# A change to a kernel

A Trainium2 kernel in Tile for eight cores. Each change is traced through the code before it is run; then its result is given, and at the end why.

## The inputs

From the reference program:

~~~python
D_MODEL = 1024
BATCH = 1
SEQ = 1024
DEPTH = 2
ALPHA = (2 * DEPTH) ** 0.25
BETA = (8 * DEPTH) ** -0.25
N_EVEN = (DEPTH + 1) // 2
N_ODD = DEPTH // 2
CHUNK = 128
A_WIDTH = D_MODEL // 2
A_GROUPS = 4
A_GROUP_DIM = A_WIDTH // A_GROUPS
B_HEADS = 8
B_KV_HEADS = 2
B_HEAD_DIM = (D_MODEL // 2) // B_HEADS
CMP_STRIDE = 16
CMP_BLOCK = 2 * CMP_STRIDE
SEL_BLOCK = 64
N_SELECT = 16
WINDOW = 512
Q_BLOCK = 128
N_BUCKETS = 32
MAX_DISTANCE = 1024
CONV_WIDTH = 31
FFN_HIDDEN = ((8 * D_MODEL // 3 + 255) // 256) * 256
PROJ_WIDTH = 2 * A_WIDTH + B_HEADS * B_HEAD_DIM + 6 * B_KV_HEADS * B_HEAD_DIM + 3 * B_HEADS
NEG_INF = -1e30
FORCE = 1e9
kernel_name = "hybrid_gmlp_nsa_conformer_deepnorm"
~~~

The reference program's inputs, by name, type and shape, before any split over the cores:

~~~text
x: bfloat16 [1, 1024, 1024]
rel_bias: bfloat16 [32, 8]
hyb_w_in: bfloat16 [1, 1024, 2328]
hyb_w_out: bfloat16 [1, 1024, 1024]
gmlp_ln_g: bfloat16 [1, 512]
gmlp_ln_b: bfloat16 [1, 512]
gmlp_w_s: bfloat16 [1, 4, 128, 128]
gmlp_b_s: bfloat16 [1, 4, 128]
cmp_pe_k: bfloat16 [1, 32, 64]
cmp_w1_k: bfloat16 [1, 2048, 64]
cmp_w2_k: bfloat16 [1, 64, 64]
cmp_pe_v: bfloat16 [1, 32, 64]
cmp_w1_v: bfloat16 [1, 2048, 64]
cmp_w2_v: bfloat16 [1, 64, 64]
conv_w_in: bfloat16 [1, 1024, 2048]
conv_b_in: bfloat16 [1, 2048]
conv_dw_w: bfloat16 [1, 31, 1024]
conv_dw_b: bfloat16 [1, 1024]
conv_ln_g: bfloat16 [1, 1024]
conv_ln_b: bfloat16 [1, 1024]
conv_w_out: bfloat16 [1, 1024, 1024]
conv_b_out: bfloat16 [1, 1024]
ffn_w_gate: bfloat16 [2, 1024, 2816]
ffn_w_up: bfloat16 [2, 1024, 2816]
ffn_w_down: bfloat16 [2, 2816, 1024]
norm_mix_g: bfloat16 [2, 1024]
norm_mix_b: bfloat16 [2, 1024]
norm_ffn_g: bfloat16 [2, 1024]
norm_ffn_b: bfloat16 [2, 1024]
~~~

## The kernel

This version passes the check below. Lines that stand in the diff are not repeated here, as marked.

~~~python
import numpy as np
import ml_dtypes
import concourse.bass as bass
import concourse.tile as tile
from concourse import mybir
from concourse.masks import make_identity
AF = mybir.ActivationFunctionType
ALU = mybir.AluOpType
AX = mybir.AxisListType
BF = mybir.dt.bfloat16
F32 = mybir.dt.float32
P = 128
D = 1024
T = 1024
HID = 2816
ALPHA = 4 ** 0.25
EPS = 1e-5
MASK = -1e30
FLOOR = -1e29
BUCKET_START = [0, 1, 2, 3, 4, 5, 6, 7, 8, 9, 10, 11, 12, 13, 14, 15, 16, 21, 27, 35, 46, 59, 77, 99,
                128, 166, 216, 280, 363, 470, 609, 790]
WIN = 512
L_S = 1151
L_W = 767
L_C = 2016
OFF_G, OFF_W, OFF_C = 0, L_S, L_S + L_W
L_ALL = 8 * 512
def input_shard_spec():
    return {"rel_bias": (None, ("core_a", "core_b", "hbm"))}
def _one_hot():
    starts = np.array(BUCKET_START)
    oh = np.zeros((33, L_ALL), np.float32)
    def put(off, dists, limit=None):
        for n, d in enumerate(dists):
            if d < 0 or (limit is not None and d >= limit):
                oh[32, off + n] = 1.0
            else:
                oh[np.searchsorted(starts, d, side="right") - 1, off + n] = 1.0
    put(OFF_G, 1023 - np.arange(L_S))
    put(OFF_W, 639 - np.arange(L_W), WIN)
    put(OFF_C, 992 - np.arange(L_C))
    return oh.astype(ml_dtypes.bfloat16)
def kernel(tc, ins, outs):
# ... lines 44 to 50 stand in the diff
    oh_dram = nc.inline_tensor(_one_hot(), name="bucket_onehot")
    gtab = nc.dram_tensor("gtab", [8, 512], BF)
    const = tc.alloc_tile_pool(name="const", bufs=1)
    ring = tc.alloc_tile_pool(name="ring", bufs=9)
# ... lines 55 to 61 stand in the diff
        t = ring.tile([P, kt, n], BF, name="wt", tag="wt")
        d = nc.sync.dma_start(t[:], src)
        for h in hold:
            tc.add_manual_dep(d.ins, h.name, sync_dep, reason="leave the queues to the exchange")
        hold.clear()
        if len(w_dmas) >= depth:
# ... lines 68 to 73 stand in the diff
    nc.vector.tensor_scalar(ident_a[:], ident[:], ALPHA, None, ALU.mult)
    flip = const.tile([P, P], BF, name="flip")
# ... lines 76 to 83 stand in the diff
    nc.gpsimd.memset(mhalf[:], -0.5)
    def rsqrt_to(out, var):
        tmp = work.tile([P, 1], F32, name="rs_tmp")
        nc.vector.tensor_scalar(tmp[:], var, EPS, None, ALU.add)
        nc.gpsimd.tensor_tensor(out, tmp[:], mhalf[:], ALU.pow)
# ... lines 89 to 117 stand in the diff
    rows = {}
    n_rows = 0
    for nm, ap in [("gmlp_b_s", ins["gmlp_b_s"][0])] + [
            (f"{nm}{layer}", ins[nm][layer].rearrange("(k p) -> k p", p=P))
            for nm, layer in (("norm_mix_g", 0), ("norm_mix_b", 0), ("norm_ffn_g", 0), ("norm_ffn_b", 0), ("conv_ln_g", 0),
                              ("conv_ln_b", 0), ("norm_mix_g", 1), ("norm_mix_b", 1))]:
        rows[nm] = n_rows
        nc.gpsimd.dma_start(prm[n_rows:n_rows + ap.shape[0], :], ap)
        n_rows += ap.shape[0]
    dwr = [const.tile([124, P], BF, name=f"dwr{i}") for i in range(2)]
# ... lines 128 to 156 stand in the diff
                src = ps[:, q * P:(q + 1) * P].rearrange("p (g d) -> p g d", g=2).unsqueeze(2).broadcast_to([P, 2, 4, 64])
                if q % 2:
                    nc.vector.tensor_copy(dst, src)
                else:
# ... lines 161 to 175 stand in the diff
        v = [list(p) for p in a.ap]
        v[0] = [step, parts]
        return bass.AP(tensor=a.tensor, offset=a.offset, ap=v)
    tab_s = att.tile([P, T], BF, name="tab_s")
    tab_w = att.tile([P, 640], BF, name="tab_w")
    tab_c = att.tile([63, T], BF, name="tab_c")
# ... lines 182 to 259 stand in the diff
            zf = z[:].rearrange("p a b -> p (a b)")
            off = (7 - i) * P if nm == "s" else (5 - n) * P
            for lo in range(0, n * P, 512):
                w = min(512, n * P - lo)
                ps = psA.tile([P, 512], F32, name="psa", tag="a")
# ... lines 265 to 391 stand in the diff
    psY = tc.alloc_tile_pool(name="psY", bufs=1, space=bass.MemoryType.PSUM)
    lat = tc.alloc_tile_pool(name="lat", bufs=1)
    def new_y():
        return [psY.tile([P, 512], F32, name=f"y{h}", tag=f"y{h}") for h in range(2)]
    def residual(y, xTt):
        for k in range(8):
            nc.tensor.matmul(y[k // 4][:, k % 4 * P:k % 4 * P + P], xTt[:, k, :], ident_a[:], start=(k % 4 == 0), stop=False)
    def ln_stats(y):
        st = work.tile([P, 2, 6], F32, name="st2")
        mv = work.tile([P, 2], F32, name="mv")
        rs = work.tile([P, 1], F32, name="rs")
        for h in range(2):
            nc.vector.bn_stats(st[:, h, :], y[h][:])
        nc.vector.bn_aggr(mv[:], st[:])
        rsqrt_to(rs[:], mv[:, 1:2])
        return mv, rs
    def ln_T(y, g_row, b_row, func=None):
        mv, rs = ln_stats(y)
        nmr = work.tile([P, 1], F32, name="nmr")
        nc.vector.scalar_tensor_tensor(nmr[:], mv[:, 0:1], -1.0, rs[:], ALU.mult, ALU.mult)
        xn = [lat.tile([P, 512], F32, name=f"xn{h}", tag=f"xn{h}") for h in range(2)]
        xt = lat.tile([P, 8, P], BF, name="xt", tag="xt", bufs=2)
        nc.vector.tensor_scalar(xn[0][:], y[0][:], mv[:, 0:1], rs[:], ALU.subtract, ALU.mult)
        nc.scalar.activation(xn[1][:], y[1][:], AF.Identity, bias=nmr[:], scale=rs[:])
        g0, b0 = rows[g_row], rows[b_row]
        for h in range(2):
            pt = psT.tile([P, 4, P], F32, name="ptf", tag="t")
            for k in range(4):
                nc.tensor.transpose(pt[:, k, :], xn[h][:, k * P:(k + 1) * P], identf[:])
            for k in range(4 * h, 4 * h + 4):
                g, b = prmT[:, g0 + k:g0 + k + 1], prmT[:, b0 + k:b0 + k + 1]
                if func is not None and h == 0:
                    nc.scalar.activation(xt[:, k, :], pt[:, k % 4, :], func, bias=b, scale=g)
                elif func is not None:
                    nc.vector.tensor_scalar(xn[0][:, k % 4 * P:k % 4 * P + P], pt[:, k % 4, :], g, b, ALU.mult, ALU.add)
                elif k % 2 == 0:
                    nc.vector.tensor_scalar(xt[:, k, :], pt[:, k % 4, :], g, b, ALU.mult, ALU.add)
                else:
                    nc.scalar.activation(xt[:, k, :], pt[:, k % 4, :], AF.Identity, bias=b, scale=g)
            if func is not None and h == 1:
                nc.scalar.activation(xt[:, 4:8, :], xn[0][:].rearrange("p (k t) -> p k t", t=P), func)
        return xt
    def ffn(xt, layer, y, side=None):
        wd_src = ins["ffn_w_down"][layer].rearrange("(k p) n -> p k n", p=P)
        def down(c, hT, wd, kts):
            last = c == len(chunks) - 1
            for h, q in [(h, q) for h in range(2) for q in range(kts)] if last else [(h, q) for q in range(kts) for h in range(2)]:
                nc.tensor.matmul(y[h][:], hT[:, q, :], wd[:, q, h * 512:(h + 1) * 512],
                                 start=False, stop=(last and q == kts - 1))
        pend = None
        for c, (lo, n) in enumerate(chunks):
            kts = n // P
            if c == 1 and layer == 0:
                hold.append(arrived.ins)
            wg = wtile(cols("ffn_w_gate", layer, lo, n), 8, n)
            wu = wtile(cols("ffn_w_up", layer, lo, n), 8, n)
            wd = wtile(wd_src[:, c * 4:c * 4 + kts, :], kts, D)
            pg = psA.tile([P, 512], F32, name="psa", tag="a")
            pu = psA.tile([P, 512], F32, name="psa", tag="a")
            for ps, w in ((pg, wg), (pu, wu)):
                for q in range(kts):
                    for k in range(8):
                        nc.tensor.matmul(ps[:, q * P:(q + 1) * P], w[:, k, q * P:(q + 1) * P], xt[:, k, :], start=(k == 0),
                                         stop=(k == 7))
            if c == 0:
                residual(y, xt)
# ... lines 458 to 467 stand in the diff
        down(*pend)
# ... lines 469 to 474 stand in the diff
    x1 = ln_T(y, "norm_mix_g0", "norm_mix_b0")
    cv = tc.alloc_tile_pool(name="cv", bufs=1)
# ... lines 477 to 492 stand in the diff
    w_ci = [wtile(cols("conv_w_in", 0, c * 512, 512), 8, 512) for c in (2, 0, 3, 1)]
    w_co = [wtile(cols("conv_w_out", 0, c * 512, 512), 8, 512) for c in range(2)]
    hp = cv.tile([P, 8, 160], BF, name="hp")
    acc = [cv.tile([P, P], F32, name=f"acc{n}") for n in range(2)]
    accb = [cv.tile([P, P], BF, name=f"accb{n}") for n in range(2)]
    yc = new_y()
    for c in range(2):
        c4 = slice(4 * c, 4 * c + 4)
        pg = psA.tile([P, 4, P], F32, name="psa", tag="a")
# ... lines 502 to 508 stand in the diff
        nc.scalar.activation(th[:], pg[:], AF.Tanh, scale=0.5)
        nc.vector.scalar_tensor_tensor(hp[:, c4, 32:160], th[:], 1.0, pa[:], ALU.add, ALU.mult)
        hsend = cv.tile([P, 4, 30], BF, name=f"hsend{c}")
        nc.vector.tensor_copy(hsend[:], hp[:, c4, 130:160])
        halo = cv.tile([P, 9, 4, 30], BF, name=f"halo{c}")
        nc.gpsimd.memset(halo[:, 0], 0.0)
        hflat = halo[:].rearrange("p r k t -> p r (k t)")[:, 1:9, :]
        with tc.collective(replica_groups=groups, shared_outs=[hflat], sems=1) as cc:
            (recv,) = cc.sems
            inc = cc.remote_dma_broadcast_einops(hflat, hsend[:].rearrange("p k t -> p (k t)"), remote_sem=recv,
                                                 repeat="R p f -> S p R f")
            cc.wait_inc(recv, inc, acquire=[hflat])
        hc = nc.gpsimd.tensor_copy(hp[:, c4, 2:32], halo[:, bass.ds(pid, 1), :, :].rearrange("p o k t -> p (o k) t"))
    hold.append(hc.ins)
    shares = [(0, range(0, 31)), (1, range(0, 14))]
    for n, (ct, taps) in enumerate(shares):
        for tp in taps:
            h_, w_ = hp[:, ct, 2 + tp:130 + tp], dwT[:, tp, ct:ct + 1]
            if tp == taps[0]:
                nc.vector.tensor_scalar(acc[n][:], h_, w_, None, ALU.mult)
# ... lines 529 to 535 stand in the diff
            nc.tensor.matmul(yc[ct // 4][:, ct % 4 * P:ct % 4 * P + P], hp[:, ct, 2 + tp:130 + tp], diag[ct][:, tp, :], start=False,
                             stop=(ct == 7 and tp == 30))
    for n, (ct, _) in enumerate(shares):
        nc.tensor.matmul(yc[0][:, ct * P:(ct + 1) * P], accb[n][:], ident[:], start=False, stop=(n == 1))
    sT = ln_T(yc, "conv_ln_g0", "conv_ln_b0", AF.Silu)
# ... lines 541 to 547 stand in the diff
            nc.tensor.matmul(y[h][:], sT[:, k, :], w_co[h][:, k, :], start=False, stop=(k == 7))
    x3 = ln_T(y, "norm_mix_g1", "norm_mix_b1")
    cv.release()
    fin = tc.alloc_tile_pool(name="fin", bufs=1)
    gbf = fin.tile([P, 2, D], BF, name="gbf")
    y = new_y()
    ffn(x3, 1, y)
    for j, nm in enumerate(("norm_ffn_g", "norm_ffn_b")):
        nc.sync.dma_start(gbf[:, j, :], ins[nm][1:2, :].broadcast_to([P, D]))
    mv, rs = ln_stats(y)
    zf = fin.tile([P, D], F32, name="zf")
    mine = fin.tile([P, D], BF, name="mine")
    every = fin.tile([P, 8, D], BF, name="every")
    for h in range(2):
        hs = slice(h * 512, h * 512 + 512)
        nc.vector.scalar_tensor_tensor(zf[:, hs], y[h][:], mv[:, 0:1], gbf[:, 0, hs], ALU.subtract, ALU.mult)
        nc.vector.scalar_tensor_tensor(mine[:, hs], zf[:, hs], rs[:], gbf[:, 1, hs], ALU.mult, ALU.add)
    with tc.collective(replica_groups=groups, shared_outs=[every[:]], sems=1) as cc:
        (recv,) = cc.sems
        inc = cc.remote_dma_broadcast_einops(every[:], mine[:], remote_sem=recv, repeat="R p f -> S p R f")
        cc.wait_inc(recv, inc, acquire=[every[:]])
    nc.sync.dma_start(outs[0][0].rearrange("(r p) f -> p r f", p=P), every[:])
    order.__exit__(None, None, None)
    for pl in (fin, lat, psY, psT, psA, work, ring, const):
        pl.release()
~~~

## The check

Each version is built for the chip and then run in the instruction-level simulator with its race detector on. The run must end, and the outputs must be finite and agree with the reference within bounds. A version can fail by a data race, a semaphore race, a deadlock, NaN or inf, wrong values, a read of memory that it has not written, or a refusal by the build. The simulator fills memory that was never written with NaN and refuses most reads of bytes that still belong to an earlier tile. Tile gives a tile its slot at its first write; tiles of one tag take their slots in the order in which the code first writes them, while other ready work may be reordered; a deadlock over slots is found when the kernel is built.

## Change 1, to the kernel above

~~~diff
--- before.py
+++ after.py
@@ -44,7 +44,7 @@
     nc = tc.nc
     groups = [list(range(8))]
     pid = nc.partition_id()
-    order = tc.manual_schedule(engines={mybir.EngineType.SP})
+    order = tc.manual_schedule()
     order.__enter__()
     x = ins["x"][0]
     w_in = ins["hyb_w_in"][0]
@@ -55,7 +55,6 @@
     work = tc.alloc_tile_pool(name="work", bufs=2)
     psA = tc.alloc_tile_pool(name="psA", bufs=4, space=bass.MemoryType.PSUM)
     psT = tc.alloc_tile_pool(name="psT", bufs=2, space=bass.MemoryType.PSUM)
-    after_dep = mybir.DependencyInfo(mybir.DependencyClass.NoSync, mybir.DependencyReason.SCHED_ONLY)
     sync_dep = mybir.DependencyInfo(mybir.DependencyClass.Sync, mybir.DependencyReason.DATA)
     w_dmas, hold = [], []
     def wtile(src, kt, n, depth=3):
@@ -68,6 +67,8 @@
             tc.add_manual_dep(d.ins, w_dmas[-depth].ins.name, sync_dep, reason="bounded prefetch depth")
         w_dmas.append(d)
         return t
+    ones = const.tile([P, 512], BF, name="ones")
+    nc.vector.memset(ones[:], 1.0)
     ident = const.tile([P, P], BF, name="ident")
     make_identity(nc, ident[:])
     ident_a = const.tile([P, P], BF, name="ident_a")
@@ -76,8 +77,6 @@
     nc.gpsimd.memset(flip[:], 0.0)
     nc.gpsimd.affine_select(out=flip[:], in_=flip[:], pattern=[[1, P]], compare_op=ALU.not_equal, fill=1.0, base=-127,
                             channel_multiplier=1)
-    ones = const.tile([P, P], BF, name="ones")
-    nc.vector.memset(ones[:], 1.0)
     identf = const.tile([P, P], F32, name="identf")
     nc.vector.tensor_copy(identf[:], ident[:])
     mhalf = const.tile([P, 1], F32, name="mhalf")
@@ -89,29 +88,38 @@
     att = tc.alloc_tile_pool(name="att", bufs=1)
     psS = tc.alloc_tile_pool(name="psS", bufs=2, space=bass.MemoryType.PSUM)
     w_in_k = w_in.rearrange("(k p) n -> p k n", p=P)
+    def cols(name, layer, lo, n):
+        return ins[name][layer].rearrange("(k p) n -> p k n", p=P)[:, :, lo:lo + n]
+    def keep_warm(n):
+        ps = psA.tile([P, 512], F32, name="psa", tag="a")
+        for _ in range(n):
+            nc.tensor.matmul(ps[:], ones[:, 0:P], ones[:], start=True, stop=True)
     xo = att.tile([P, D], BF, name="xo")
     nc.sync.dma_start(xo[:], x[bass.ds(pid * P, P), :])
-    w_qkv = [wtile(w_in_k[:, :, lo:lo + n], 8, n) for lo, n in ((1024, 512), (1536, 512))]
+    w_qkv = [wtile(w_in_k[:, :, 1024:1536], 8, 512)]
     early = tc.alloc_tile_pool(name="early", bufs=1)
     oh = early.tile([33, L_ALL], BF, name="oh")
     nc.sync.dma_start(oh[:], oh_dram[:, :])
     tbl = att.tile([33, 1], BF, name="tbl")
     nc.vector.memset(tbl[32:33, :], MASK)
     nc.sync.dma_start(tbl[0:32, :], ins["rel_bias"][:, :])
-    w_qkv.append(wtile(w_in_k[:, :, 2048:2328], 8, 280))
-    def cols(name, layer, lo, n):
-        return ins[name][layer].rearrange("(k p) n -> p k n", p=P)[:, :, lo:lo + n]
-    w_uv = [None, None]
-    w_uv[1] = wtile(w_in_k[:, :, 512:1024], 8, 512)
-    w2 = att.tile([P, 64], BF, name="w2")
-    nc.gpsimd.dma_start(w2[0:64, :], ins["cmp_w2_k"][0])
-    nc.gpsimd.dma_start(w2[64:128, :], ins["cmp_w2_v"][0])
+    w_qkv += [wtile(w_in_k[:, :, lo:lo + n], 8, n) for lo, n in ((1536, 512), (2048, 280))]
+    K_S, K_W, K_C, V_C, Q_, V_S, V_W, G_, BLK = 0, 64, 128, 192, 256, 320, 385, 450, 456
+    send = att.tile([P, 8, BLK], BF, name="send")
+    rcv = att.tile([P, 8, BLK], BF, name="rcv")
+    q_s = att.tile([P, T], BF, name="q_s")
+    q_w = att.tile([P, T], BF, name="q_w")
+    kcT = att.tile([P, 63], BF, name="kcT")
+    v_c = att.tile([63, 65], BF, name="v_c")
+    nc.gpsimd.memset(send[:, :, V_S + 64:V_S + 65], 1.0)
+    nc.gpsimd.memset(send[:, :, V_W + 64:BLK], 1.0)
+    nc.gpsimd.memset(q_s[64:128, :], 0.0)
+    nc.gpsimd.memset(q_w[0:64, :], 0.0)
+    nc.gpsimd.memset(kcT[64:128, :], 0.0)
+    nc.gpsimd.memset(v_c[:, 64:65], 1.0)
     pe = att.tile([32, 2, 64], BF, name="pe")
     nc.gpsimd.dma_start(pe[:, 0, :], ins["cmp_pe_k"][0])
     nc.gpsimd.dma_start(pe[:, 1, :], ins["cmp_pe_v"][0])
-    gln = att.tile([P, 2, 512], BF, name="gln")
-    nc.gpsimd.dma_start(gln[:, 0, :], ins["gmlp_ln_g"][0:1, :].broadcast_to([P, 512]))
-    nc.gpsimd.dma_start(gln[:, 1, :], ins["gmlp_ln_b"][0:1, :].broadcast_to([P, 512]))
     wsn = att.tile([P, 4, P], BF, name="wsn")
     nc.gpsimd.dma_start(wsn[:], ins["gmlp_w_s"][0].rearrange("g t s -> t g s"))
     prm = const.tile([72, P], BF, name="prm")
@@ -128,29 +136,32 @@
     dw_rows = ins["conv_dw_w"][0].rearrange("t (k p) -> (t k) p", p=P)
     for i in range(2):
         nc.gpsimd.dma_start(dwr[i][:], dw_rows[i * 124:(i + 1) * 124, :])
-    brow = const.tile([P, 4 * D], BF, name="brow")
-    nc.gpsimd.memset(brow[:], 0.0)
-    for j, (nm, n) in enumerate((("conv_b_in", 2 * D), ("conv_b_out", D), ("conv_dw_b", D))):
-        o = (0, 2 * D, 3 * D)[j]
-        nc.gpsimd.dma_start(brow[0:1, o:o + n], ins[nm][:, :])
+    w2 = att.tile([P, 64], BF, name="w2")
+    nc.gpsimd.dma_start(w2[0:64, :], ins["cmp_w2_k"][0])
+    nc.gpsimd.dma_start(w2[64:128, :], ins["cmp_w2_v"][0])
     def transpose_into(dst, src, n):
         pt = psT.tile([P, 8, P], BF, name="pst", tag="t")
         for k in range(n):
             nc.tensor.transpose(pt[:, k, :], src[:, k * P:(k + 1) * P], ident[:])
         return nc.vector.tensor_copy(dst, pt[:, 0:n, :])
     xoT = const.tile([P, 8, P], BF, name="xoT")
+    keep_warm(6)
     transpose_into(xoT[:], xo, 8)
-    K_S, K_W, K_C, V_C, Q_, V_S, V_W, G_, BLK = 0, 64, 128, 192, 256, 320, 385, 450, 456
-    send = att.tile([P, 8, BLK], BF, name="send")
-    rcv = att.tile([P, 8, BLK], BF, name="rcv")
-    nc.gpsimd.memset(send[:, :, V_S + 64:V_S + 65], 1.0)
-    nc.gpsimd.memset(send[:, :, V_W + 64:BLK], 1.0)
+    keep_warm(4)
+    gs = [att.tile([P, 512], BF, name=f"gs{b}") for b in range(2)]
     for c, n in ((0, 512), (1, 512), (2, 280)):
         ps = psA.tile([P, 512], F32, name="psa", tag="a")
         for k in range(8):
             nc.tensor.matmul(ps[:, 0:n], xoT[:, k, :], w_qkv[c][:, k, :], start=(k == 0), stop=(k == 7))
         if c == 0:
             nc.vector.tensor_scalar(send[:, :, Q_:Q_ + 64], ps[:].rearrange("p (s d) -> p s d", s=8), 0.125, None, ALU.mult)
+            for b in range(2):
+                ps = psA.tile([P, 512], F32, name="psa", tag="a")
+                for r in range(4):
+                    cc_ = b * 4 + r
+                    nc.tensor.matmul(ps[32 * r:32 * r + 32, :], tbl[:].broadcast_to([33, 32]), oh[:, cc_ * 512:(cc_ + 1) * 512],
+                                     start=True, stop=True, tile_position=(0, 32 * r))
+                (nc.scalar.copy if b else nc.vector.tensor_copy)(gs[b][:], ps[:])
         else:
             for q, off in enumerate((K_C, V_C, K_S, V_S) if c == 1 else (K_W, V_W)):
                 dst = send[:, :, off:off + 64].rearrange("p (g s) d -> p g s d", g=2)
@@ -161,15 +172,15 @@
                     nc.scalar.copy(dst, src)
         if c == 2:
             nc.vector.tensor_copy(send[:, :, G_:G_ + 3], ps[:, 256:280].rearrange("p (s d) -> p s d", s=8))
+    with tc.collective(replica_groups=groups, shared_outs=[rcv[:]], sems=1) as cc:
+        (recv,) = cc.sems
+        inc = cc.remote_dma_broadcast_einops(rcv[:], send[:], remote_sem=recv, rearrange="R p S f -> S p R f")
+        cc.wait_inc(recv, inc, acquire=[rcv[:]])
     for b in range(2):
-        ps = psA.tile([P, 512], F32, name="psa", tag="a")
-        for r in range(4):
-            c = b * 4 + r
-            nc.tensor.matmul(ps[32 * r:32 * r + 32, :], tbl[:].broadcast_to([33, 32]), oh[:, c * 512:(c + 1) * 512], start=True,
-                             stop=True, tile_position=(0, 32 * r))
-        gs = work.tile([P, 512], BF, name="gs")
-        nc.scalar.copy(gs[:], ps[:])
-        nc.sync.dma_start(gtab[b * 4:b * 4 + 4, :], gs[0:P:32, :])
+        nc.sync.dma_start(gtab[b * 4:b * 4 + 4, :], gs[b][0:P:32, :])
+    w1 = att.tile([P, 32, 64], BF, name="w1")
+    nc.sync.dma_start(w1[0:64], ins["cmp_w1_k"][0].rearrange("(l d) o -> d l o", d=64))
+    nc.sync.dma_start(w1[64:128], ins["cmp_w1_v"][0].rearrange("(l d) o -> d l o", d=64))
     gflat = gtab[:, :].flatten()
     def toeplitz(off, parts, step, n):
         a = gflat[off:off + n].unsqueeze(0).broadcast_to([parts, n])
@@ -182,78 +193,62 @@
     nc.sync.dma_start(tab_s[:], toeplitz(OFF_G, P, 1, T))
     nc.sync.dma_start(tab_w[:], toeplitz(OFF_W, P, 1, 640))
     nc.sync.dma_start(tab_c[:], toeplitz(OFF_C, 63, 16, T))
-    with tc.collective(replica_groups=groups, shared_outs=[rcv[:]], sems=1) as cc:
-        (recv,) = cc.sems
-        inc = cc.remote_dma_broadcast_einops(rcv[:], send[:], remote_sem=recv, rearrange="R p S f -> S p R f")
-        cc.wait_inc(recv, inc, acquire=[rcv[:]])
-    k_T = att.tile([P, T], BF, name="k_T")
-    kv_c = att.tile([P, T + 32], BF, name="kv_c")
-    q_s = att.tile([P, T], BF, name="q_s")
-    q_w = att.tile([P, T], BF, name="q_w")
-    nc.gpsimd.memset(q_s[64:128, :], 0.0)
-    nc.gpsimd.memset(q_w[0:64, :], 0.0)
-    pt = psT.tile([P, 8, P], BF, name="pst", tag="t")
-    for i in range(8):
-        t_ = nc.tensor.transpose(pt[0:64, i, :], rcv[:, i, Q_:Q_ + 64], flip[:], tile_position=(0, 0))
-        nc.tensor.transpose(pt[64:128, i, :], rcv[:, i, Q_:Q_ + 64], flip[:], tile_position=(0, 64))
-    hold.append(t_.ins)
-    nc.vector.tensor_copy(q_s[0:64, :], pt[0:64].rearrange("p a b -> p (a b)"))
-    nc.scalar.copy(q_w[64:128, :], pt[64:128].rearrange("p a b -> p (a b)"))
-    pt = psT.tile([P, 8, P], BF, name="pst", tag="t")
-    for i in range(8):
-        nc.tensor.transpose(pt[:, i, :], rcv[:, i, K_S:K_S + P], ident[:])
-    nc.vector.tensor_copy(k_T[:, 0:512], pt[:, 0:4].rearrange("p a b -> p (a b)"))
-    nc.scalar.copy(k_T[:, 512:1024], pt[:, 4:8].rearrange("p a b -> p (a b)"))
-    pt = psT.tile([P, 8, P], BF, name="pst", tag="t")
-    for i in range(8):
-        nc.tensor.transpose(pt[:, i, :], rcv[:, i, K_C:K_C + P], ident[:])
-    nc.scalar.copy(kv_c[:, 0:T], pt[:].rearrange("p a b -> p (a b)"))
-    gate = att.tile([P, 8, 3], F32, name="gate")
-    nc.scalar.activation(gate[:], rcv[:, :, G_:G_ + 3], AF.Tanh, scale=0.5)
-    nc.vector.tensor_scalar(gate[:], gate[:], 0.5, 0.5, ALU.mult, ALU.add)
-    w1 = att.tile([P, 32, 64], BF, name="w1")
-    w1_d = nc.sync.dma_start(w1[0:64], ins["cmp_w1_k"][0].rearrange("(l d) o -> d l o", d=64))
-    tc.add_manual_dep(w1_d.ins, hold.pop().name, sync_dep, reason="leave the queues to the exchange")
-    nc.sync.dma_start(w1[64:128], ins["cmp_w1_v"][0].rearrange("(l d) o -> d l o", d=64))
-    w_uv[0] = wtile(w_in_k[:, :, 0:512], 8, 512)
-    w_o = [wtile(cols("hyb_w_out", 0, c * 512, 512), 8, 512) for c in range(2)]
-    chunks = [(c * 512, min(512, HID - c * 512)) for c in range(6)]
     prmT = const.tile([P, 72], F32, name="prmT")
     dwT = const.tile([P, 31, 8], F32, name="dwT")
     wsT = att.tile([P, 4, P], BF, name="wsT")
-    def gelu(out, src, shape, nm, bias=None):
-        hz = work.tile(shape, F32, name=f"hz_{shape[1]}")
-        t = work.tile(shape, F32, name=f"gt_{shape[1]}")
-        if bias is None:
-            nc.scalar.mul(hz[:], src, 0.5)
-        else:
-            nc.vector.tensor_scalar(hz[:], src, bias, 0.5, ALU.add, ALU.mult)
-        nc.gpsimd.tensor_tensor(t[:], hz[:], hz[:], ALU.mult)
-        nc.gpsimd.tensor_scalar(t[:], t[:], 4 * 0.044715, 1.0, ALU.mult, ALU.add)
-        nc.gpsimd.tensor_tensor(t[:], t[:], hz[:], ALU.mult)
-        nc.scalar.activation(t[:], t[:], AF.Tanh, scale=2 * 0.7978845608028654)
-        nc.gpsimd.tensor_tensor(t[:], t[:], hz[:], ALU.mult)
-        nc.gpsimd.tensor_tensor(out, t[:], hz[:], ALU.add)
-    uv = [None, None]
-    def project_uv(c):
-        ps = psA.tile([P, 512], F32, name="psa", tag="a")
-        for k in range(8):
-            nc.tensor.matmul(ps[:], xoT[:, k, :], w_uv[c][:, k, :], start=(k == 0), stop=(k == 7))
-        uv[c] = att.tile([P, 512], F32, name=f"uv{c}")
-        gelu(uv[c][:], ps[:], [P, 512], f"uv{c}")
-    project_uv(1)
+    kv_c = att.tile([P, T + 32], BF, name="kv_c")
+    pt = psT.tile([P, 8, P], BF, name="pst", tag="t")
+    nc.tensor.transpose(pt[:, 0, 0:n_rows], prm[0:n_rows, :], ident[0:n_rows, 0:n_rows])
+    nc.tensor.transpose(pt[:, 1, 0:32], pe[:].rearrange("p a b -> p (a b)"), ident[0:32, 0:32])
+    for i in range(2):
+        nc.tensor.transpose(pt[:, 2 + i, 0:124], dwr[i][:], ident[0:124, 0:124])
+    for g in range(4):
+        nc.tensor.transpose(pt[:, 4 + g, :], wsn[:, g, :], ident[:])
+    nc.vector.tensor_copy(prmT[:, 0:n_rows], pt[:, 0, 0:n_rows])
+    nc.vector.tensor_copy(kv_c[:, T:T + 32], pt[:, 1, 0:32])
+    for i in range(2):
+        nc.vector.tensor_scalar(dwT[:].rearrange("p t k -> p (t k)")[:, i * 124:(i + 1) * 124], pt[:, 2 + i, 0:124], 0.5, None,
+                                ALU.mult)
+    nc.vector.tensor_copy(wsT[:], pt[:, 4:8, :])
+    keep_warm(6)
+    k_T = att.tile([P, T], BF, name="k_T")
+    def queries(lo):
+        pt = psT.tile([P, 4, P], BF, name="pst", tag="t")
+        for i in range(4):
+            nc.tensor.transpose(pt[0:64, i, :], rcv[:, lo + i, Q_:Q_ + 64], flip[:], tile_position=(0, 0))
+        for i in range(4):
+            t_ = nc.tensor.transpose(pt[64:128, i, :], rcv[:, lo + i, Q_:Q_ + 64], flip[:], tile_position=(0, 64))
+        cs = slice(lo * P, lo * P + 512)
+        nc.vector.tensor_copy(q_s[0:64, cs], pt[0:64].rearrange("p a b -> p (a b)"))
+        nc.scalar.copy(q_w[64:128, cs], pt[64:128].rearrange("p a b -> p (a b)"))
+        return t_
+    hold.append(queries(4).ins)
+    for half, copy in ((0, nc.vector.tensor_copy), (1, nc.scalar.copy)):
+        pt = psT.tile([P, 4, P], BF, name="pst", tag="t")
+        for i in range(4):
+            nc.tensor.transpose(pt[:, i, :], rcv[:, 4 * half + i, K_S:K_S + P], ident[:])
+        copy(k_T[:, 512 * half:512 * half + 512], pt[:].rearrange("p a b -> p (a b)"))
+    w_uv = [None, None]
+    w_uv[1] = wtile(w_in_k[:, :, 512:1024], 8, 512)
+    w_uv[0] = wtile(w_in_k[:, :, 0:512], 8, 512)
+    gln = att.tile([P, 2, 512], BF, name="gln")
+    nc.sync.dma_start(gln[:, 0, :], ins["gmlp_ln_g"][0:1, :].broadcast_to([P, 512]))
+    nc.sync.dma_start(gln[:, 1, :], ins["gmlp_ln_b"][0:1, :].broadcast_to([P, 512]))
+    w_o = [wtile(cols("hyb_w_out", 0, c * 512, 512), 8, 512) for c in range(2)]
+    chunks = [(c * 512, min(512, HID - c * 512)) for c in range(6)]
     o_all = const.tile([P, 8, 64], BF, name="o_all")
     early.release()
     prob = tc.alloc_tile_pool(name="prob", bufs=3)
+    gate = att.tile([P, 8, 3], F32, name="gate")
     m_all = att.tile([P, 8, 2], F32, name="m_all")
     negm = att.tile([P, 8, 2], F32, name="negm")
     m_c = att.tile([P, 8], F32, name="m_c")
     BR = {"s": (0, q_s, tab_s, V_S), "w": (1, q_w, tab_w, V_W)}
+    zs, prs, pTs = {}, {}, {}
     def extent(i, nm):
         lo = 0 if nm == "s" else max(0, i - 4)
         return lo, i + 1 - lo
-    def softmax_row(i):
-        out = {}
+    def logits(i):
         for nm, (b, qq, tab, _) in BR.items():
             j0, n = extent(i, nm)
             z = prob.tile([P, 8 if nm == "s" else 5, P], F32, name=f"z{nm}", tag=f"z{nm}")
@@ -265,127 +260,179 @@
                 nc.tensor.matmul(ps[:, 0:w], qq[:, i * P:(i + 1) * P], k_T[:, j0 * P + lo:j0 * P + lo + w], start=True, stop=True)
                 nc.vector.tensor_tensor_reduce(zf[:, lo:lo + w], ps[:, 0:w], tab[:, off + lo:off + lo + w], 1.0,
                                                m_all[:, i, b:b + 1] if lo else FLOOR, ALU.add, ALU.max, m_all[:, i, b:b + 1])
-            out[nm] = zf, n
+            zs[nm, i] = zf[:, 0:n * P]
         nc.vector.tensor_scalar(negm[:, i, :], m_all[:, i, :], -1.0, None, ALU.mult)
-        pr = {}
-        for nm, (zf, n) in out.items():
+    def exponentials(i):
+        for nm, (b, _, _, _) in BR.items():
+            j0, n = extent(i, nm)
             pq = prob.tile([P, 8 if nm == "s" else 5, P], BF, name=f"p{nm}", tag=f"p{nm}")
-            nc.scalar.activation(pq[:].rearrange("p a b -> p (a b)")[:, 0:n * P], zf[:, 0:n * P], AF.Exp,
-                                 bias=negm[:, i, BR[nm][0]:BR[nm][0] + 1])
-            pr[nm] = pq
-        return pr
-    def weigh_row(i, pr, po):
-        nc.tensor.matmul(po[:, i % 2, 0, :], pcT[:, i, :], v_c[:], start=True, stop=True)
+            nc.scalar.activation(pq[:].rearrange("p a b -> p (a b)")[:, 0:n * P], zs.pop((nm, i)), AF.Exp, bias=negm[:, i, b:b + 1])
+            prs[nm, i] = pq
+    def turn(i):
+        for nm in BR:
+            j0, n = extent(i, nm)
+            pt = psS.tile([P, 8, P], BF, name="ptp", tag="s")
+            pq = prs.pop((nm, i))
+            for j in range(n):
+                nc.tensor.transpose(pt[:, j, :], pq[:, j, :], flip[:])
+            pT = prob.tile([P, 8 if nm == "s" else 5, P], BF, name=f"t{nm}", tag=f"t{nm}", bufs=2)
+            (nc.scalar.copy if nm == "s" else nc.vector.tensor_copy)(pT[:, 0:n, :], pt[:, 0:n, :])
+            pTs[nm, i] = pT
+    def weigh(i, po):
         for nm, (b, _, _, vo) in BR.items():
             j0, n = extent(i, nm)
-            pt = psS.tile([P, 8, P], BF, name="ptp", tag="s")
-            for j in range(n):
-                nc.tensor.transpose(pt[:, j, :], pr[nm][:, j, :], flip[:])
-            pT = prob.tile([P, 8 if nm == "s" else 5, P], BF, name=f"t{nm}", tag=f"t{nm}", bufs=2)
-            (nc.scalar.copy if nm == "s" else nc.vector.tensor_copy)(pT[:, 0:n, :], pt[:, 0:n, :])
+            pT = pTs.pop((nm, i))
             for j in range(n):
                 nc.tensor.matmul(po[:, i % 2, 1 + b, :], pT[:, j, :], rcv[:, j0 + j, vo:vo + 65], start=(j == 0), stop=(j == n - 1))
-    def outputs(i0, po):
+    def outputs(i0, po, add):
+        for i in (i0, i0 + 1):
+            nc.tensor.matmul(po[:, i % 2, 0, :], pcT[:, i, :], v_c[:], start=True, stop=True)
         den = work.tile([P, 2, 3], F32, name="den")
         nc.vector.tensor_scalar(den[:], po[:, :, :, 64], 1e-30, None, ALU.max)
         nc.vector.reciprocal(den[:], den[:])
         nc.vector.tensor_tensor(den[:], den[:], gate[:, i0:i0 + 2, :], ALU.mult)
         br = work.tile([P, 2, 3, 64], F32, name="br")
         nc.vector.tensor_tensor(br[:], po[:, :, :, 0:64], den[:].unsqueeze(3).broadcast_to([P, 2, 3, 64]), ALU.mult)
-        nc.gpsimd.tensor_tensor(br[:, :, 0, :], br[:, :, 0, :], br[:, :, 1, :], ALU.add)
-        nc.gpsimd.tensor_tensor(o_all[:, i0:i0 + 2, :], br[:, :, 0, :], br[:, :, 2, :], ALU.add)
-    prs = {i: softmax_row(i) for i in (7, 6)}
+        add.tensor_tensor(br[:, :, 0, :], br[:, :, 0, :], br[:, :, 1, :], ALU.add)
+        add.tensor_tensor(o_all[:, i0:i0 + 2, :], br[:, :, 0, :], br[:, :, 2, :], ALU.add)
+    def gelu(out, src, n, bias=None):
+        hz = work.tile([P, n], F32, name=f"hz_{n}")
+        t = work.tile([P, n], F32, name=f"gt_{n}")
+        if bias is None:
+            nc.scalar.mul(hz[:], src, 0.5)
+        else:
+            nc.vector.tensor_scalar(hz[:], src, bias, 0.5, ALU.add, ALU.mult)
+        nc.gpsimd.tensor_tensor(t[:], hz[:], hz[:], ALU.mult)
+        nc.gpsimd.tensor_scalar(t[:], t[:], 4 * 0.044715, 1.0, ALU.mult, ALU.add)
+        nc.gpsimd.tensor_tensor(t[:], t[:], hz[:], ALU.mult)
+        yield
+        nc.scalar.activation(t[:], t[:], AF.Tanh, scale=2 * 0.7978845608028654)
+        nc.gpsimd.tensor_tensor(t[:], t[:], hz[:], ALU.mult)
+        nc.gpsimd.tensor_tensor(out, t[:], hz[:], ALU.add)
+        yield
+    uv = [att.tile([P, 512], F32, name=f"uv{c}") for c in range(2)]
+    def project_uv(c):
+        ps = psT.tile([P, 512], F32, name="psu", tag="t")
+        for k in range(8):
+            nc.tensor.matmul(ps[:], xoT[:, k, :], w_uv[c][:, k, :], start=(k == 0), stop=(k == 7))
+        return gelu(uv[c][:], ps[:], 512)
+    logits(7)
+    nc.scalar.activation(gate[:], rcv[:, :, G_:G_ + 3], AF.Tanh, scale=0.5)
+    nc.vector.tensor_scalar(gate[:], gate[:], 0.5, 0.5, ALU.mult, ALU.add)
     pt = psT.tile([P, 8, P], BF, name="pst", tag="t")
-    nc.tensor.transpose(pt[:, 0, 0:32], pe[:].rearrange("p a b -> p (a b)"), ident[0:32, 0:32])
-    nc.vector.tensor_copy(kv_c[:, T:T + 32], pt[:, 0, 0:32])
-    ps = psA.tile([P, 512], F32, name="psa", tag="a")
+    for i in range(8):
+        nc.tensor.transpose(pt[:, i, :], rcv[:, i, K_C:K_C + P], ident[:])
+    nc.scalar.copy(kv_c[:, 0:T], pt[:].rearrange("p a b -> p (a b)"))
+    queries(0)
+    exponentials(7)
+    logits(6)
+    ps = psT.tile([P, 512], F32, name="psu", tag="t")
     for l in range(32):
         for half in range(2):
-            pr = slice(64 * half, 64 * half + 64)
-            nc.tensor.matmul(ps[pr, 0:65], w1[pr, l, :], kv_c[pr, l:l + 1025:16], start=(l == 0), stop=(l == 31),
+            pr_ = slice(64 * half, 64 * half + 64)
+            nc.tensor.matmul(ps[pr_, 0:65], w1[pr_, l, :], kv_c[pr_, l:l + 1025:16], start=(l == 0), stop=(l == 31),
                              tile_position=(64 * half, 64 * half))
     cb = att.tile([P, 1], F32, name="cb")
     nc.vector.tensor_copy(cb[:], ps[:, 64:65])
     h1 = att.tile([P, 63], BF, name="h1")
-    gelu(h1[:], ps[:, 0:63], [P, 63], "h1", cb[:])
-    kcT = att.tile([P, 63], BF, name="kcT")
-    v_c = att.tile([63, 65], BF, name="v_c")
-    nc.gpsimd.memset(kcT[64:128, :], 0.0)
-    nc.gpsimd.memset(v_c[:, 64:65], 1.0)
-    ps = psA.tile([P, 512], F32, name="psa", tag="a")
+    act_h1 = gelu(h1[:], ps[:, 0:63], 63, cb[:])
+    next(act_h1)
+    act_v = project_uv(1)
+    exponentials(6)
+    next(act_h1)
+    next(act_v)
+    logits(5)
+    turn(7)
+    ps = psT.tile([P, 512], F32, name="psu", tag="t")
     nc.tensor.matmul(ps[0:64, 0:63], w2[0:64, :], h1[0:64, :], start=True, stop=True)
+    nc.tensor.matmul(ps[0:63, 64:128], h1[64:128, :], w2[64:128, :], start=True, stop=True)
     nc.vector.tensor_copy(kcT[0:64, :], ps[0:64, 0:63])
-    ps = psA.tile([P, 512], F32, name="psa", tag="a")
-    nc.tensor.matmul(ps[0:63, 0:64], h1[64:128, :], w2[64:128, :], start=True, stop=True)
-    nc.vector.tensor_copy(v_c[:, 0:64], ps[0:63, 0:64])
-    prs[5] = softmax_row(5)
-    project_uv(0)
-    ps = psA.tile([P, 8, 64], F32, name="psa", tag="a")
+    nc.vector.tensor_copy(v_c[:, 0:64], ps[0:63, 64:128])
+    exponentials(5)
+    next(act_v)
+    logits(4)
+    turn(6)
+    po = psT.tile([P, 2, 3, 65], F32, name="po", tag="t")
+    weigh(7, po)
+    psc = psT.tile([P, 8, 64], F32, name="psu", tag="t")
     for i in range(8):
-        nc.tensor.matmul(ps[:, i, 0:63], q_s[:, i * P:(i + 1) * P], kcT[:], start=True, stop=False)
-        nc.tensor.matmul(ps[:, i, 0:63], tab_c[:, (7 - i) * P:(8 - i) * P], ident[0:63, 0:63], start=False, stop=True)
-    nc.vector.tensor_reduce(m_c[:], ps[:, :, 0:63], AX.X, ALU.max)
+        nc.tensor.matmul(psc[:, i, 0:63], q_s[:, i * P:(i + 1) * P], kcT[:], start=True, stop=False)
+        nc.tensor.matmul(psc[:, i, 0:63], tab_c[:, (7 - i) * P:(8 - i) * P], ident[0:63, 0:63], start=False, stop=True)
+    nc.vector.tensor_reduce(m_c[:], psc[:, :, 0:63], AX.X, ALU.max)
     nc.vector.tensor_scalar(m_c[:], m_c[:], FLOOR, -1.0, ALU.max, ALU.mult)
     zc = att.tile([P, 8, 63], F32, name="zcmp")
-    nc.vector.tensor_tensor(zc[:], ps[:, :, 0:63], m_c[:].unsqueeze(2).broadcast_to([P, 8, 63]), ALU.add)
+    nc.vector.tensor_tensor(zc[:], psc[:, :, 0:63], m_c[:].unsqueeze(2).broadcast_to([P, 8, 63]), ALU.add)
+    exponentials(4)
     pc = att.tile([P, 8, 64], BF, name="pc")
     nc.scalar.activation(pc[:, :, 0:63], zc[:], AF.Exp)
-    pt = psT.tile([P, 8, P], BF, name="pst", tag="t")
+    logits(3)
+    turn(5)
+    weigh(6, po)
+    pt = psS.tile([P, 8, P], BF, name="ptp", tag="s")
     for i in range(8):
         nc.tensor.transpose(pt[0:63, i, :], pc[:, i, 0:63], flip[:])
     pcT = att.tile([63, 8, P], BF, name="pcT")
     nc.scalar.copy(pcT[:], pt[0:63])
-    po = None
-    for i in range(7, -1, -1):
-        if i % 2:
-            po = psT.tile([P, 2, 3, 65], F32, name="po", tag="t")
-        weigh_row(i, prs.pop(i), po)
-        if i >= 3:
-            prs[i - 3] = softmax_row(i - 3)
-        if i % 2 == 0:
-            outputs(i, po)
-        if i == 5:
-            pt = psT.tile([P, 8, P], BF, name="pst", tag="t")
-            nc.tensor.transpose(pt[:, 0, 0:n_rows], prm[0:n_rows, :], ident[0:n_rows, 0:n_rows])
-            nc.vector.tensor_copy(prmT[:, 0:n_rows], pt[:, 0, 0:n_rows])
-            pt = psT.tile([P, 8, P], BF, name="pst", tag="t")
-            for g in range(4):
-                nc.tensor.transpose(pt[:, g, :], wsn[:, g, :], ident[:])
-            nc.vector.tensor_copy(wsT[:], pt[:, 0:4, :])
-            nc.gpsimd.affine_select(out=wsT[:], in_=wsT[:], pattern=[[0, 4], [1, P]], compare_op=ALU.is_ge, fill=0.0, base=0,
-                                    channel_multiplier=-1)
-            pt = psT.tile([P, 8, P], BF, name="pst", tag="t")
-            for i in range(2):
-                nc.tensor.transpose(pt[:, i, 0:124], dwr[i][:], ident[0:124, 0:124])
-                nc.vector.tensor_scalar(dwT[:].rearrange("p t k -> p (t k)")[:, i * 124:(i + 1) * 124], pt[:, i, 0:124], 0.5, None,
-                                        ALU.mult)
-            st = work.tile([P, 6], F32, name="st1")
-            mv = work.tile([P, 2], F32, name="mv")
-            rs = work.tile([P, 1], F32, name="rs")
-            nc.vector.bn_stats(st[:], uv[1][:])
-            nc.vector.bn_aggr(mv[:], st[:])
-            rsqrt_to(rs[:], mv[:, 1:2])
-            vf = att.tile([P, 512], F32, name="vf")
-            vz = att.tile([P, 512], BF, name="vz")
-            nc.gpsimd.tensor_scalar(vf[:], uv[1][:], mv[:, 0:1], rs[:], ALU.subtract, ALU.mult)
-            nc.gpsimd.tensor_tensor(vf[:], vf[:], gln[:, 0, :], ALU.mult)
-            nc.gpsimd.tensor_tensor(vz[:], vf[:], gln[:, 1, :], ALU.add)
-            ps = psA.tile([P, 512], F32, name="psa", tag="a")
-            for g in range(4):
-                nc.tensor.matmul(ps[:, g * P:(g + 1) * P], wsT[:, g, :], vz[:, g * P:(g + 1) * P], start=True, stop=True)
-            cat = att.tile([P, 512], BF, name="cat")
-            r0 = rows["gmlp_b_s"]
-            for g in range(4):
-                gs_ = slice(g * P, (g + 1) * P)
-                nc.vector.scalar_tensor_tensor(cat[:, gs_], ps[:, gs_], prmT[:, r0 + g:r0 + g + 1], uv[0][:, gs_], ALU.add, ALU.mult)
-            catT = const.tile([P, 8, P], BF, name="catT")
-            transpose_into(catT[:, 0:4, :], cat, 4)
+    exponentials(3)
+    st = work.tile([P, 6], F32, name="st1")
+    mv = work.tile([P, 2], F32, name="mv")
+    rs = work.tile([P, 1], F32, name="rs")
+    nc.vector.bn_stats(st[:], uv[1][:])
+    nc.vector.bn_aggr(mv[:], st[:])
+    rsqrt_to(rs[:], mv[:, 1:2])
+    vf = att.tile([P, 512], F32, name="vf")
+    vz = att.tile([P, 512], BF, name="vz")
+    nc.gpsimd.tensor_scalar(vf[:], uv[1][:], mv[:, 0:1], rs[:], ALU.subtract, ALU.mult)
+    nc.gpsimd.affine_select(out=wsT[:], in_=wsT[:], pattern=[[0, 4], [1, P]], compare_op=ALU.is_ge, fill=0.0, base=0,
+                            channel_multiplier=-1)
+    logits(2)
+    turn(4)
+    po2 = psT.tile([P, 2, 3, 65], F32, name="po", tag="t")
+    weigh(5, po2)
+    outputs(6, po, nc.gpsimd)
+    exponentials(2)
+    nc.gpsimd.tensor_tensor(vf[:], vf[:], gln[:, 0, :], ALU.mult)
+    nc.gpsimd.tensor_tensor(vz[:], vf[:], gln[:, 1, :], ALU.add)
+    logits(1)
+    turn(3)
+    weigh(4, po2)
+    outputs(4, po2, nc.gpsimd)
+    exponentials(1)
+    act_u = project_uv(0)
+    next(act_u)
+    logits(0)
+    turn(2)
+    po = psT.tile([P, 2, 3, 65], F32, name="po", tag="t")
+    weigh(3, po)
+    exponentials(0)
+    turn(1)
+    weigh(2, po)
+    outputs(2, po, nc.vector)
+    po2 = psT.tile([P, 2, 3, 65], F32, name="po", tag="t")
+    turn(0)
+    weigh(1, po2)
+    weigh(0, po2)
+    outputs(0, po2, nc.vector)
+    next(act_u)
+    brow = const.tile([P, 4 * D], BF, name="brow")
     b_all = const.tile([P, 8, 64], BF, name="b_all")
     with tc.collective(replica_groups=groups, shared_outs=[b_all[:]], sems=1) as cc:
         (recv,) = cc.sems
         inc = cc.remote_dma_broadcast_einops(b_all[:], o_all[:], remote_sem=recv, rearrange="R p S f -> S p R f")
         cc.wait_inc(recv, inc, acquire=[b_all[:]])
-    arrived = transpose_into(catT[:, 4:8, :], b_all[:].rearrange("p h d -> p (h d)"), 4)
+    nc.gpsimd.memset(brow[:], 0.0)
+    for nm, o, n in (("conv_b_in", 0, 2 * D), ("conv_b_out", 2 * D, D), ("conv_dw_b", 3 * D, D)):
+        nc.gpsimd.dma_start(brow[0:1, o:o + n], ins[nm][:, :])
+    ps = psA.tile([P, 512], F32, name="psa", tag="a")
+    for g in range(4):
+        nc.tensor.matmul(ps[:, g * P:(g + 1) * P], wsT[:, g, :], vz[:, g * P:(g + 1) * P], start=True, stop=True)
+    cat = att.tile([P, 512], BF, name="cat")
+    r0 = rows["gmlp_b_s"]
+    for g in range(4):
+        gs_ = slice(g * P, (g + 1) * P)
+        nc.vector.scalar_tensor_tensor(cat[:, gs_], ps[:, gs_], prmT[:, r0 + g:r0 + g + 1], uv[0][:, gs_], ALU.add, ALU.mult)
+    catT = const.tile([P, 8, P], BF, name="catT")
+    transpose_into(catT[:, 0:4, :], cat, 4)
     prob.release()
     psS.release()
     att.release()
@@ -458,10 +505,10 @@
             sg = lat.tile([P, 512], F32, name="sg", tag="sg", bufs=2)
             nc.scalar.activation(sg[:, 0:n], pg[:, 0:n], AF.Silu)
             hT = lat.tile([P, 4, P], BF, name="hT", tag="hT", bufs=2)
-            hi = nc.vector.tensor_tensor(hT[:, 0:kts, :], sg[:, 0:n].rearrange("p (q t) -> p q t", t=P),
+            nc.vector.tensor_tensor(hT[:, 0:kts, :], sg[:, 0:n].rearrange("p (q t) -> p q t", t=P),
                                          pu[:, 0:n].rearrange("p (q t) -> p q t", t=P), ALU.mult)
             if side:
-                side(c, hi)
+                side(c)
             if pend:
                 down(*pend)
             pend = (c, hT, wd, kts)
@@ -469,6 +516,8 @@
     y = new_y()
     residual(y, xoT)
     for k0 in (0, 4):
+        if k0:
+            arrived = transpose_into(catT[:, 4:8, :], b_all[:].rearrange("p h d -> p (h d)"), 4)
         for h in range(2):
             for k in range(k0, k0 + 4):
                 nc.tensor.matmul(y[h][:], catT[:, k, :], w_o[h][:, k, :], start=False, stop=(k == 7))
@@ -477,16 +526,14 @@
     diag = {ct: cv.tile([P, 31, P], BF, name=f"dg{ct}") for ct in range(1, 8)}
     dve_diag = [(1, tp) for tp in range(14, 31)] + [(ct, tp) for ct in (2, 3, 4) for tp in range(31)]
     pool_diag = [(ct, tp) for ct in (5, 6, 7) for tp in range(0, 31, 4)]
-    def make_diag(c, hi):
+    def make_diag(c):
         for ct, tp in dve_diag[19 * c:19 * c + 19]:
-            d = nc.vector.tensor_scalar(diag[ct][:, tp, :], ident[:], dwT[:, tp, ct:ct + 1], None, ALU.mult)
-            tc.add_manual_dep(d.ins, hi.ins.name, after_dep, reason="beside the feed-forward")
+            nc.vector.tensor_scalar(diag[ct][:, tp, :], ident[:], dwT[:, tp, ct:ct + 1], None, ALU.mult)
         if c == 0:
             for ct, tp in pool_diag:
                 n = min(4, 31 - tp)
-                d = nc.gpsimd.tensor_tensor(diag[ct][:, tp:tp + n, :], ident[:].unsqueeze(1).broadcast_to([P, n, P]),
+                nc.gpsimd.tensor_tensor(diag[ct][:, tp:tp + n, :], ident[:].unsqueeze(1).broadcast_to([P, n, P]),
                                             dwT[:, tp:tp + n, ct:ct + 1].broadcast_to([P, n, P]), ALU.mult)
-                tc.add_manual_dep(d.ins, hi.ins.name, sync_dep, reason="after the first norm")
     y = new_y()
     ffn(x1, 0, y, make_diag)
     x2 = ln_T(y, "norm_ffn_g0", "norm_ffn_b0")
@@ -502,7 +549,7 @@
         pa = psA.tile([P, 4, P], F32, name="psa", tag="a")
         for ps, w, off in ((pg, w_ci[2 * c], 1024 + c * 512), (pa, w_ci[2 * c + 1], c * 512)):
             for q in range(4):
-                nc.tensor.matmul(ps[:, q, :], brow[:, off + q * P:off + q * P + P], ones[:], start=True, stop=False)
+                nc.tensor.matmul(ps[:, q, :], brow[:, off + q * P:off + q * P + P], ones[:, 0:P], start=True, stop=False)
                 for k in range(8):
                     nc.tensor.matmul(ps[:, q, :], w[:, k, q * P:(q + 1) * P], x2[:, k, :], start=False, stop=(k == 7))
         th = lat.tile([P, 4, P], F32, name="th", tag="sg", bufs=2)
@@ -529,7 +576,7 @@
             else:
                 nc.vector.scalar_tensor_tensor((accb if tp == taps[-1] else acc)[n][:], h_, w_, acc[n][:], ALU.mult, ALU.add)
     for h in range(2):
-        nc.tensor.matmul(yc[h][:], ones[:], brow[:, 3 * D + h * 512:3 * D + h * 512 + 512], start=True,
+        nc.tensor.matmul(yc[h][:], ones[:, 0:P], brow[:, 3 * D + h * 512:3 * D + h * 512 + 512], start=True,
                          stop=False)
     for ct in (1, 2, 3, 4, 5, 6, 7):
         for tp in range(14 if ct == 1 else 0, 31):
@@ -541,7 +588,7 @@
     y = new_y()
     residual(y, x2)
     for h in range(2):
-        nc.tensor.matmul(y[h][:], ones[:], brow[:, 2 * D + h * 512:2 * D + h * 512 + 512], start=False,
+        nc.tensor.matmul(y[h][:], ones[:, 0:P], brow[:, 2 * D + h * 512:2 * D + h * 512 + 512], start=False,
                          stop=False)
     for h in range(2):
         for k in range(8):
~~~

### Trace

1. The hunks in the diff's order.
 - `tc.manual_schedule()` drops the engine set; `after_dep` goes.
 - `ones` grows to [P, 512]; the old [P, P] tile goes.
 - `keep_warm` writes psA tag "a". The memsets of `send`, `q_s`, `q_w`, `kcT`, `v_c` move up, `w2` moves below, `w_uv` and `gln` move down, and `brow` moves late.
 - The bias-table matmuls move into `c == 0`, with `gs[0..1]` in att.
 - The rcv collective moves ahead of the gtab DMAs. The parameter transposes share one psT tile. `queries(lo)` splits the query transposes.
 - Attention becomes `logits`, `exponentials`, `turn`, `weigh`, `outputs`; `gelu` becomes a generator.
 - The two `w2` products now share one psT tile.
 - `arrived` moves into the `k0` loop. `make_diag` loses its manual deps. `ones[:, 0:P]` replaces `ones[:]`.

2. Full program order. With every engine in written order, a wait on an earlier line cannot close a cycle; a slot whose release is written later could. The manual deps name earlier instructions: `hold.append(queries(4).ins)` precedes `w_uv[1]`, and `arrived` is set at `k0 == 4`, before `ffn(x1, 0, ...)` appends it. No backward edge.

3. Tag "t" of psT, two slots. The order is: xoT, parameters, queries(4), two K halves, K_C, queries(0), the w1 product, uv1, the w2 product, `po`, `psc`, `po2`. Is `po2` blocked? `po` is held until `outputs(6, po, ...)`, which is written after `weigh(5, po2)`. `psc` has its last read in `zc`, before that. Slots come from a free pool, so `po2` takes `psc`'s slot. After that: `outputs(6)` frees one slot before `project_uv(0)`; `outputs(4)` frees the other before the next `po`; uv0 is read by `next(act_u)` before that `po`; `outputs(2)` precedes the last `po2`. No cycle.

4. prob tags and psS. p tiles have 3 slots. Rows 7 and 6 are written, then `turn(7)`, row 5, `turn(6)`, row 4, `turn(5)`: three at most. Transposed tiles have 2 slots: `turn(7)`, `turn(6)`, `weigh(7)`, `turn(5)`, `weigh(6)`; at the end `turn(1)`, `weigh(2)`, `turn(0)`, `weigh(1)`, `weigh(0)`. Never three. Each z is read by its own `exponentials` before three more `logits` come. Each psS tile is copied within its own turn, or to `pcT`.

5. Generators. `gelu` yields twice, so two `next` calls raise no StopIteration. `act_h1`, `act_v` and `act_u` each get two. h1 is complete before the w2 matmuls, `uv[1]` before `bn_stats`, and `uv[0]` before `cat`. hz and t of h1 and v overlap as two tiles, against bufs=2.

6. Names and first writers. The inner `ps` in `c == 0` replaces the outer one only after `send`'s Q columns are written, and `cc_` leaves `c` alone. `gs[b]` covers 128 rows: r = 0..3 writes 0-31, 32-63, 64-95, 96-127. n_rows is 4 + 8×8 = 68, and only `prm[0:68]` is transposed and read. `kv_c` gets 1024..1055 from `pe` and 0..1023 from rcv; `l:l+1025:16` ends at 31 + 1024 = 1055. `queries(4)` and `queries(0)` fill columns 512..1023 and 0..511; `logits(7..4)` need only the first half, and psc follows both. `brow` is zeroed, loaded, then read in the convolution. Every reader has its writer.

7. Space. PSUM stays at 4 + 2 + 2 = 8 banks; psu is 2048 bytes and po is 2·3·65·4 = 1560. SBUF grows by 768 bytes for `ones`; `gs` moves 2 KiB from work to att. Growth is small.

8. `keep_warm` runs full-bank matmuls with `start=True` on memset `ones`, read by nobody. Reuse of a slot that its tile held is PE after PE in one tile position, and PSUM writes land in issue order. Closed.

9. po's groups. `weigh(7)` runs slices (1,1) then (1,2), each chain finished before the next start; the later pcT matmuls have `start=True, stop=True`. A start clears bits, not data, per the Trainium skill's PSUM page. No open chain is cut.

10. The w2 products. The old code took a fresh `ps = psA.tile(...)` for each. Now one tile holds both: `nc.tensor.matmul(ps[0:64, 0:63], w2[0:64, :], h1[0:64, :], ...)` and `nc.tensor.matmul(ps[0:63, 64:128], h1[64:128, :], w2[64:128, :], ...)`. The first contracts over partitions 0-63, so its row tile starts at 0. The second contracts over 64-127, so its row tile starts at 64. Both outputs start at partition 0, in quadrants 0 and 1 of the same 2 KiB bank; the columns, 0-62 and 64-127, are disjoint.

11. Does anything order the two? Both depend on the same h1 and w2, and nothing stands between them on PE. Two TensorE instructions in one tile get queue order and no semaphore. The Trainium skill's TensorE page says matmuls in different row groups run concurrently, starting about 4 ns apart; with 63 and 64 columns they overlap. The PSUM page says different row tiles may not access one bank at the same time, that software must order them, and that such writes of one tiling mode into one bank × quadrant raise `PSUM_COLLISION`. No printed line separates them; the suspicion stands.

12. Other row-split sites. The w1 loop uses `tile_position=(64 * half, 64 * half)`: row tiles differ, but the outputs lie in partitions 0-63 and 64-127, so different quadrants. In the shared parameter transposes K is 68, 32, 124 and 128, all starting at row 0, so the row groups overlap and cannot run beside one another. `queries` uses (0,0) and (0,64): the same rows, disjoint quadrants. None repeats step 10.

13. Weighing. The slot orders, generators and first writers close. The one open place is the pair of w2 matmuls: adjacent, unordered beyond the queue, different row tiles, one bank and quadrant. It is met on every schedule, since program order makes them neighbours. The forecast is a PSUM bank conflict between those two writes; the remaining doubt is whether the simulator's detector covers a pair on one engine.

Verdict before the run: it fails with a data race (chance of passing: 35 in 100).

### Result

The version failed with a data race.

~~~text
concourse.bass_interp.WorkerRaceCondition: Worker process crashed during simulation: 1 (exit code 1), 2 (exit code 1), 3 (exit code 1), 4 (exit code 1), 5 (exit code 1), 6 (exit code 1), 7 (exit code 1), 8 (exit code 1)
Worker 1 raised bass_rust.PsumBankConflict: PSUM bank conflict (core 0): PE WRITE(psu_538) and the earlier PE WRITE(psu_538) both use PSUM bank 4, partitions 0-31, and nothing orders them: the earlier instruction is PE instruction #388 and engine PE is only synchronized with PE instructions through #336. PSUM collision: two Tensor Engine matmuls from different row tiles (stationary operands at SBUF partitions 0 and 64, tiling mode 64x64) write the same PSUM bank quadrant (partitions 0-63 and 0-62) without ordering. The PE array runs different row tiles of one tiling mode concurrently; on trn2  [cut]
Prior Instruction I-539 :  PE Matmult wait:S[Pool_88]>=16 out=[dt.float32@psu_538_set:[[512, 64], [1, 63]]] in=[dt.bfloat16@h1_475_set:[[63, 64], [1, 63]], dt.bfloat16@w2_189_set:[[64, 64], [1, 64]]] start_tensor_calc=True stop_tensor_calc=True tile_size=(64, 64) tile_position=(0, 0) ldweights=False  update:S[PE_88]++1 layer=timed_kernel
Current Instruction I-540 :  PE Matmult wait:S[DMASW7_88]>=32 out=[dt.float32@psu_538_set+64:[[512, 63], [1, 64]]] in=[dt.bfloat16@w2_189_set+4096:[[64, 64], [1, 64]], dt.bfloat16@h1_475_set+4032:[[63, 64], [1, 63]]] start_tensor_calc=True stop_tensor_calc=True tile_size=(64, 64) tile_position=(64, 0) ldweights=False  update:S[PE_88]++1 layer=timed_kernel
Prior Instruction Traceback:
File "kernel.py", line 347, in kernel
nc.tensor.matmul(ps[0:64, 0:63], w2[0:64, :], h1[0:64, :], start=True, stop=True)
~~~

## Trying a fix

Steps 10, 11 and 13 found it: I-539 and I-540 are the two `w2` products into `psu_538`, bank 4, row tiles 0 and 64, overlapping on partitions 0-31. The message is cut after "on trn2". The repair must supply a second bank; `psA` has one without adding a `psT` slot.

~~~diff
--- before.py
+++ after.py
@@ -346,7 +346,8 @@
     ps = psT.tile([P, 512], F32, name="psu", tag="t")
     nc.tensor.matmul(ps[0:64, 0:63], w2[0:64, :], h1[0:64, :], start=True, stop=True)
-    nc.tensor.matmul(ps[0:63, 64:128], h1[64:128, :], w2[64:128, :], start=True, stop=True)
+    psv = psA.tile([P, 512], F32, name="psa", tag="a")
+    nc.tensor.matmul(psv[0:63, 0:64], h1[64:128, :], w2[64:128, :], start=True, stop=True)
     nc.vector.tensor_copy(kcT[0:64, :], ps[0:64, 0:63])
-    nc.vector.tensor_copy(v_c[:, 0:64], ps[0:63, 64:128])
+    nc.vector.tensor_copy(v_c[:, 0:64], psv[0:63, 0:64])
     exponentials(5)
     next(act_v)
~~~

The two live tiles cannot share a bank, so the row tiles may run together. The new `psA` tile takes one of four existing slots; the `logits` tiles before it have their readers written earlier, and the copy to `v_c` precedes `logits(4)`, so no slot cycle appears. PSUM stays at 8 banks. The other row-split site, the `w1` loop, uses disjoint quadrants. The remaining doubt is a later fault, since the run stopped at PE instruction #388. Chance of passing: 85 in 100.

The patched version passed the check.

The run confirms that separate banks end the report, that no slot deadlock arises when the kernel is built, and that no later fault follows in the simulator; the patched version was not run on a chip. The patch cures the fault, adds no order between the two products, and gives up only their shared tile. Two readings need correcting. "The repair must supply a second bank": outputs in disjoint quadrants, or a real wait between the two products, would also meet the rule. "the run stopped at PE instruction #388": #388 is the earlier write.

## Why change 1 failed

The deciding rule is in the Trainium skill's PSUM page: different row tiles must not access one bank at the same time, and software must order them. Before the change each product had its own `psA` tile, hence its own bank. On a chip. The page measured error 1004 at 4 or more fp32 columns per matmul, and these have 63 and 64; this pair on a chip is not run.

The trace in hindsight. The forecast before the run was right. Steps 10 and 11 hold and decide the case. Two side claims, in steps 5 and 8, are false, and one in step 6 is false as a statement about columns.

Step 5: "hz and t of h1 and v overlap as two tiles, against bufs=2". The names `f"hz_{n}"` and `f"gt_{n}"` give n = 63 for h1 and 512 for v, so the tags differ and each holds one tile here.

Step 6: "`logits(7..4)` need only the first half". They read query columns 512..1023, the half that is filled first, by `queries(4)`; the conclusion survives.

Step 8: "in one tile position". The bias-table matmuls also write psA tag "a", at `tile_position=(0, 32 * r)`; all of them start at row 0, so the conclusion survives.

Step 2 rests on a guess that `manual_schedule()` covers every engine. The result settles step 13's doubt: the detector does report a pair on one engine.

To carry over. When a change merges matmul outputs into one PSUM tile, compare the start partitions of the stationary operands and the tiling modes: different row tiles of one tiling mode writing the same bank and quadrant need an ordering beyond the queue, even at disjoint columns; separate banks or quadrants remove the need.
